# A change to a kernel

A Trainium2 kernel in raw Bass. Each change is traced through the code before it is run; then its result is given, and at the end why.

## The inputs

From the reference program:

~~~python
D_MODEL = 1024
BATCH = 1
SEQ = 2048
DEPTH = 1
DEC_BATCH = 8
DEC_SEQ = 8
PAST_LEN = 16384
PAGE_SIZE = 128
N_META = 16
HEAD_DIM = 64
ATT_HEADS = D_MODEL // HEAD_DIM
KV_HEADS = ATT_HEADS // 4
GQA_GROUP = ATT_HEADS // KV_HEADS
ATT_WIDTH = ATT_HEADS * HEAD_DIM
KV_WIDTH = KV_HEADS * HEAD_DIM
WINDOW = 128
ATT_SCALE = HEAD_DIM ** -0.5
ML_HEADS = 4
ML_WIDTH = D_MODEL
ML_DHEAD = ML_WIDTH // ML_HEADS
CHUNK = 128
ROPE_THETA = 10000.0
RMS_EPS = 1e-6
IN_WIDTHS = (ATT_WIDTH, KV_WIDTH, KV_WIDTH, ATT_WIDTH, ML_WIDTH, ML_WIDTH, ML_WIDTH, ML_WIDTH, ML_WIDTH, ML_HEADS, ML_HEADS, D_MODEL, D_MODEL)
N_IN = sum(IN_WIDTHS)
F_GATE_OFF = sum(IN_WIDTHS[:10])
kernel_name = "hybrid_swa_sink_mlstm_gated_merge_step"
_drawn_inputs = setup_inputs
def setup_inputs(seed: int = 0) -> dict:
    key = jax.random.key(seed)
    ks = jax.random.split(key, 20)
    f32 = jnp.float32
    x_prompt = jax.random.normal(ks[0], (BATCH, SEQ, D_MODEL), f32)
    x_sample = jax.random.normal(ks[1], (DEC_BATCH, DEC_SEQ, D_MODEL), f32)
    cache_win_k = jax.random.normal(ks[2], (DEPTH, DEC_BATCH, WINDOW, KV_HEADS, HEAD_DIM), f32)
    cache_win_v = jax.random.normal(ks[3], (DEPTH, DEC_BATCH, WINDOW, KV_HEADS, HEAD_DIM), f32)
    cache_meta_k = jax.random.normal(ks[4], (DEPTH, DEC_BATCH, N_META, KV_HEADS, HEAD_DIM), f32)
    cache_meta_v = jax.random.normal(ks[5], (DEPTH, DEC_BATCH, N_META, KV_HEADS, HEAD_DIM), f32)
    state_C = 0.05 * jax.random.normal(ks[6], (DEPTH, DEC_BATCH, ML_HEADS, ML_DHEAD, ML_DHEAD), f32)
    state_n = 0.1 * jnp.abs(jax.random.normal(ks[7], (DEPTH, DEC_BATCH, ML_HEADS, ML_DHEAD), f32))
    state_m = jax.random.normal(ks[8], (DEPTH, DEC_BATCH, ML_HEADS), f32)
    meta_tokens = jax.random.normal(ks[9], (N_META, D_MODEL), f32)
    g_pre = 1.0 + 0.05 * jax.random.normal(ks[10], (DEPTH, D_MODEL), f32)
    w_in = jax.random.normal(ks[11], (DEPTH, D_MODEL, N_IN), f32) * (D_MODEL ** -0.5)
    b_in = 0.02 * jax.random.normal(ks[12], (DEPTH, N_IN), f32)
    b_in = b_in.at[:, F_GATE_OFF:F_GATE_OFF + ML_HEADS].add(jnp.linspace(3.0, 6.0, ML_HEADS, dtype=f32))
    sinks = 0.5 * jax.random.normal(ks[13], (DEPTH, ATT_HEADS), f32)
    w_pa = jax.random.normal(ks[14], (DEPTH, ATT_WIDTH, D_MODEL), f32) * (ATT_WIDTH ** -0.5)
    w_pb = jax.random.normal(ks[15], (DEPTH, ML_WIDTH, D_MODEL), f32) * (ML_WIDTH ** -0.5)
    w_out = jax.random.normal(ks[16], (DEPTH, D_MODEL, D_MODEL), f32) * (D_MODEL ** -0.5)
    g_post = 1.0 + 0.05 * jax.random.normal(ks[17], (DEPTH, D_MODEL), f32)
    return {"x_prompt": x_prompt, "x_sample": x_sample,
            "cache_win_k": cache_win_k, "cache_win_v": cache_win_v,
            "cache_meta_k": cache_meta_k, "cache_meta_v": cache_meta_v,
            "state_C": state_C, "state_n": state_n, "state_m": state_m,
            "meta_tokens": meta_tokens, "g_pre": g_pre, "w_in": w_in, "b_in": b_in, "sinks": sinks,
            "w_pa": w_pa, "w_pb": w_pb, "w_out": w_out, "g_post": g_post}
def setup_inputs(seed=0):
    import zlib
    import numpy as np
    out = dict(_drawn_inputs(seed))
    spreads = {}
    factors = {'sinks': 8.0}
    for name, (base, spread) in spreads.items():
        noise = np.random.default_rng([zlib.crc32(name.encode()), seed]).standard_normal(out[name].shape)
        drawn = base * np.exp(spread * noise) if base else spread * noise
        out[name] = __import__('jax').numpy.asarray(drawn.astype(out[name].dtype))
    for name, factor in factors.items():
        out[name] = (out[name] * factor).astype(out[name].dtype)
    return out
~~~

## The kernel

This version passes the check below. Parts that the changes do not touch are left out, as marked.

~~~python
from contextlib import ExitStack
import numpy as np
import concourse.bass as bass
from concourse import mybir
F32 = mybir.dt.float32
F32R = mybir.dt.float32r
ACT = mybir.ActivationFunctionType
ALU = mybir.AluOpType
AX_X = mybir.AxisListType.X
P = 128
D = 1024
KT = D // P
SEQ = 2048
NMETA = 16
NB = 8
DT = 8
S0 = 64
# ... lines 18 to 20 left out
KVH = 4
# ... lines 22 to 25 left out
MH = 4
MD = 256
JD = MD // P
NPT = SEQ // P
NT = NPT + 1
# ... lines 31 to 35 left out
C_VA = C_KA + KVH * HD
C_ZA = C_VA + KVH * HD
# ... lines 38 to 42 left out
C_IF = C_ZM + D
C_GA = C_IF + 2 * MH
# ... lines 45 to 50 stand in the diff
    return [("w_in", c, i * P) for i, c in enumerate(cols)]
def attn_base(n):
# ... lines 53 to 58 left out
def all_chunks():
    chunks, ml, at = [], [], []
# ... lines 61 to 75 left out
    last = np.where(r < NMETA, NMETA - 1, np.where(r < S0, r, S0 + DT * sample_of(r) + DT - 1))
# ... lines 77 to 143 left out
def load_chunk(eng, k, c):
    m, col, _ = k.chunks[c]
# ... lines 146 to 149 left out
    slot = staged(k, c)
    done = k.stage_landed[stage_slot(k, c)]
# ... lines 152 to 157 left out
def run_steps(eng, passes, slot):
    for a in range(passes):
        m0 = NT * a
        head = 3 if a == 0 else 1
        for t in range(head):
            slot(a, t, m0 + t, (m0 + t) % 2, (m0 + t) // 2)
        with eng.Fori(0, (NPT - 1 - head) // 2) as i:
            for t in (head, head + 1):
                m = m0 + t
                slot(a, 2 * i + t, 2 * i + m, m % 2, i + m // 2)
        for t in (NPT - 1, NPT):
            slot(a, t, m0 + t, (m0 + t) % 2, (m0 + t) // 2)
def all_steps(passes, slot):
    for a in range(passes):
        for t in range(NT):
            slot(a, t, NT * a + t, (NT * a + t) % 2, (NT * a + t) // 2)
def is_first(x, bound):
    return isinstance(x, int) and x < bound
def is_last(t):
    return isinstance(t, int) and t == NPT
def prompt_rows(x, t):
    return x[0, (t - 1) * P:t * P] if isinstance(t, int) else x[0, bass.ds((t - 1) * P, P)]
def prelude(nc, k):
    with ExitStack() as ctx:
        def sb(name, shape):
            return ctx.enter_context(nc.sbuf_tensor(name, shape, F32))
        def pb(name):
            return ctx.enter_context(nc.psum_tensor(name, [P, 512], F32))
        def sem(name):
            return k.sem(name)
# ... lines 188 to 226 left out
        p_a = pb("p_a")
        p_b = pb("p_b")
# ... lines 229 to 240 left out
        h_lo = sem("h_lo")
        h_hi = sem("h_hi")
# ... lines 243 to 440 left out
        def _(pe):
# ... lines 442 to 490 left out
            T.matmul(p_b[:, L_M0:L_M0 + MH], seqrow[:, :], smb[:, :], start=True, stop=True).then_inc(g_pe, 1)
# ... lines 492 to 494 left out
            T.transpose(p_a[0:MH * NT, 0:P], k.nm_col[:, :, :], k.ident[:, :]).then_inc(g_pe, 1)
# ... lines 496 to 498 left out
            T.matmul(p_a[:, 384:416], k.ones[:, :], dsel[:, :, :], start=True, stop=True).then_inc(g_pe, 1)
            pe.wait_ge(g_ac, 3)
            T.transpose(p_b[0:MH * NT, 256:256 + P], k.a_col, k.ident[:, :]).then_inc(g_pe, 1)
# ... lines 502 to 507 left out
def act_split_h(nc, k, n, u, landed, projected):
    nc.scalar.wait_ge(k.h_in[u], landed)
    if projected is not None:
        nc.scalar.wait_ge(*projected)
    nc.scalar.activation(k.h_hi[:, u], k.h_raw[:, u], ACT.Copy).then_inc(k.h_hi_ready, 1)
def pool_split_h(nc, k, n, u, projected):
    nc.gpsimd.wait_ge(k.h_hi_ready, n + 1)
    if projected is not None:
# ... lines 516 to 523 stand in the diff
    return last
def mlstm(nc, k):
    A, B, C = 0, 2 * MD, 4 * MD
    with ExitStack() as ctx:
        def sb(name, shape, dt=F32):
            return ctx.enter_context(nc.sbuf_tensor(name, shape, dt))
        def pb(name):
            return ctx.enter_context(nc.psum_tensor(name, [P, 512], F32))
        def sem(name):
            return k.sem(name)
# ... lines 534 to 537 left out
        to = sb("ml_to", [P, MD])
# ... lines 539 to 542 left out
        qkt = sb("ml_qkt", [P, 2 * JD, P])
        qat = sb("ml_qat", [P, JD, P])
        wlog = sb("ml_wlog", [P, P])
        wexp = sb("ml_wexp", [P, P])
        wqk = sb("ml_wqk", [P, P])
        kw = sb("ml_kw", [P, MD])
        cn = sb("ml_cn", [P, 2, JD, MD + 1])
# ... lines 550 to 556 stand in the diff
        nrow = sb("ml_nrow", [NB * MH + MH, MD])
        p_a, p_b, p_c, p_t = pb("ml_pa"), pb("ml_pb"), pb("ml_pc"), pb("ml_pt")
        p_s, p_n, p_u = pb("ml_ps"), pb("ml_pn"), [pb("ml_pu0"), pb("ml_pu1")]
        proj_a, proj_b, proj_c = sem("proj_a"), sem("proj_b"), sem("proj_c")
        qk_ready, vo_ready, z_ready = sem("qk_ready"), sem("vo_ready"), sem("z_ready")
# ... lines 562 to 566 left out
        kw_ready, n_done, u_done, um_done = sem("kw_ready"), sem("n_done"), sem("u_done"), sem("um_done")
        c_ready, den_step, y_ready, y_tr, yt_ready = (sem("c_ready"), sem("den_step"), sem("y_ready"), sem("y_tr"),
                                                      sem("yt_ready"))
# ... lines 570 to 575 stand in the diff
        c_out, n_tr, n_row = sem("c_out"), sem("n_tr"), sem("n_row")
        prep_in, prep_hi, prep_lo, prep_dif = sem("prep_in"), sem("prep_hi"), sem("prep_lo"), sem("prep_dif")
        prep_out = [sem("prep_out0"), sem("prep_out1")]
# ... lines 579 to 584 stand in the diff
            if n < 1 or unit >= N_PASS * KH:
                return ()
            return range(N_PAIR * unit + 2 * part, N_PAIR * unit + (2, 4, 7)[part])
        def split_plan(h, t, part):
            if not isinstance(t, int) or t < NPT - 1:
                return []
            plan = {(NPT - 1, "b"): (0, 1), (NPT - 1, "c"): (2, 3), (NPT - 1, "end"): (4, 5, 6, 7), (NPT, "b"): (8, 9)}
# ... lines 592 to 599 stand in the diff
                              k.b_in[0:1, c + h * MD:c + (h + 1) * MD].to_broadcast([P, MD])).then_inc(bias_in[h % 2], 16)
        @block.sync
        def _(sp):
# ... lines 603 to 620 left out
            def slot(h, t, n, u, half):
                if isinstance(t, int) and t == 0:
                    if h + 1 < MH:
                        if h >= 1:
                            sp.wait_ge(z_ready, NT * h)
# ... lines 626 to 630 left out
                for c in prepared(n - 1):
                    store_prep(c)
                    if c % N_PAIR == N_PAIR - 1 and c + 1 < N_PAIR * N_PASS * KH:
                        load_prep(c // N_PAIR + 1)
                if not is_first(n, 1):
# ... lines 636 to 638 left out
                    sp.dma_start(y_dram(ph, pt), yt[:, 1 - u]).then_inc(y_out[1 - u], 16)
                if not (isinstance(n, int) and n + 2 > last_n):
                    load_rows(n + 2, u)
                if isinstance(n, int) and n == 2:
                    for dst, src in ((k.o_s_wk, k.cache_win_k), (k.o_s_wv, k.cache_win_v)):
                        sp.dma_start(dst[0, :, 0:WIN - DT].rearrange("b w h d -> b (w h d)"),
                                     src[0, :, DT:WIN].rearrange("b w h d -> b (w h d)")).then_inc(shift_out, 16)
# ... lines 646 to 652 stand in the diff
                        sp.dma_start(k.o_s_c[0, b, h].rearrange("(j p) e -> p j e", p=P),
                                     cs[:, b, :, 0:MD]).then_inc(cs_out, 16)
# ... lines 655 to 658 left out
            def y_dram(h, t):
                j = KT + JD * h
                if isinstance(t, int):
                    return k.y_t[t, :, j:j + JD, :]
                return k.y_t[bass.ds(t, 1), :, j:j + JD, :].rearrange("a p j n -> (a p) j n")
            all_steps(MH, slot)
            sp.wait_ge(yt_ready, last_n + 1)
            sp.dma_start(y_dram(MH - 1, NPT), yt[:, last_n % 2]).then_inc(y_out[last_n % 2], 16)
# ... lines 667 to 674 left out
            for s in prep_out:
                sp.wait_ge(s, 16 * N_PAIR * N_PASS * KH // 2)
        @block.scalar
        def _(act):
            for c in (8, 9):
                act_split_chunk(nc, k, c)
            def slot(h, t, n, u, half):
# ... lines 682 to 699 left out
                act.wait_ge(z_ready, n + 1)
# ... lines 701 to 704 left out
                if not is_first(n, 1):
                    act.wait_ge(y_tr, n)
                    if not is_first(n, 3):
                        act.wait_ge(y_out[1 - u], 16 * (half if u else half - 1))
# ... lines 709 to 715 left out
                act_split_h(nc, k, n + 2, u, 16 * (half + 2), (proj_c, n + 1))
                splits(h, t, "end")
            def splits(h, t, part):
                for block_free, count, c in split_plan(h, t, part):
                    act.wait_ge(block_free, count)
                    act_split_chunk(nc, k, c)
            run_steps(act, MH, slot)
            act.wait_ge(y_tr, last_n + 1)
            act.wait_ge(y_out[last_n % 2], 16 * (last_n // 2))
            nc.scalar.activation(yt[:, last_n % 2], p_c[:, MD:2 * MD].rearrange("p (j c) -> p j c", c=P),
# ... lines 726 to 732 stand in the diff
                                   k.state_C[0, b, h].rearrange("(j p) e -> p j e", p=P)).then_inc(cs_in, 16)
# ... lines 734 to 740 stand in the diff
                    prepare(c)
            def prepare(c):
                G = nc.gpsimd
                unit, i = c // N_PAIR, c % N_PAIR
# ... lines 745 to 750 left out
                elif slot == T3:
# ... lines 752 to 768 left out
        def _(dve):
# ... lines 770 to 779 left out
            def evict_b(h, n, u):
# ... lines 781 to 785 left out
                V.tensor_tensor(o[:, u], p_b[:, MD:2 * MD], bias[:, h % 2, B + MD:C], ALU.add).then_inc(vo_ready, 1)
            def evict_c(h, n, u):
                dve.wait_ge(proj_c, n + 1)
                V.tensor_tensor(z[:, u], p_c[:, 0:MD], bias[:, h % 2, C:C + MD], ALU.add).then_inc(z_ready, 1)
# ... lines 790 to 792 left out
            def slot(h, t, n, u, half):
                tile0 = isinstance(t, int) and t == 0
                last = isinstance(t, int) and t == NPT
                more = not (last and h == MH - 1)
                hn = h + 1 if last else h
# ... lines 798 to 803 left out
                if not is_first(n, 1):
                    dve.wait_ge(n_done, n)
                    dve.wait_ge(wexp_ready, n)
                V.tensor_tensor(qat[:, :, :], qkt[:, 0:JD, :], rows[:, u, 1, :].unsqueeze(1).to_broadcast([P, JD, P]),
                                ALU.mult).then_inc(qat_ready, 1)
                V.scalar_tensor_tensor(out=wlog[:, :], in0=rows[:, u, 0, :], scalar=k.g_col[:, h, tc],
                                       in1=k.lmask[:, 0 if tile0 else 1, :], op0=ALU.add,
                                       op1=ALU.min).then_inc(wlog_ready, 1)
# ... lines 812 to 820 stand in the diff
                V.scalar_tensor_tensor(out=zo[:, :], in0=to[:, :], scalar=1.0, in1=z[:, u], op0=ALU.add,
                                       op1=ALU.mult).then_inc(zo_ready, 1)
                dve.wait_ge(s_done, n + 1)
                dve.wait_ge(wexp_ready, n + 1)
                V.scalar_tensor_tensor(out=wqk[:, :], in0=p_s[:, 2 * P:3 * P], scalar=MD ** -0.5, in1=wexp[:, :],
                                       op0=ALU.mult, op1=ALU.mult).then_inc(wqk_ready, 1)
                dve.wait_ge(zo_ready, n + 1)
                V.scalar_tensor_tensor(out=gate[:, :], in0=tz[:, :], scalar=1.0, in1=zo[:, :], op0=ALU.add,
                                       op1=ALU.mult).then_inc(gate_ready, 1)
                splits(h, t, "c")
                if more:
                    evict_c(hn, n + 1, 1 - u)
                if tile0:
                    if h >= 2:
                        dve.wait_ge(c_out, 16 * (h - 1))
                    dve.wait_ge(um_done, h + 1)
# ... lines 837 to 858 stand in the diff
                dve.wait_ge(den_step, 3 * n + 1)
                V.tensor_tensor(den[:, 1:2], p_n[:, MD:MD + 1], den[:, 0:1], ALU.max).then_inc(den_step, 1)
# ... lines 861 to 864 left out
                if not is_first(n, 1):
# ... lines 866 to 872 stand in the diff
                        q = V.scalar_tensor_tensor(out=cn[:, h % 2, j, :], in0=cn[:, h % 2, j, :],
                                                   scalar=k.al_col[:, h, tc], in1=p_u[j][:, 0:MD + 1],
                                                   op0=ALU.mult, op1=ALU.add)
                    q.then_inc(c_ready, 1)
                if last:
# ... lines 878 to 888 stand in the diff
                    dve_split_chunk(nc, k, c)
            run_steps(dve, MH, slot)
# ... lines 891 to 893 left out
        def _(pe):
            T = nc.tensor
# ... lines 896 to 915 stand in the diff
                for j in range(JD):
                    q = T.transpose(p_c[:, MD + j * P:MD + (j + 1) * P], y[:, j * P:(j + 1) * P], k.ident[:, :])
                q.then_inc(y_tr, 1)
            block_a(0, 0, 0, True)
            block_b(0, 0, 0, True)
            block_c(0, 0, 0, True)
            def slot(h, t, n, u, half):
                tile0 = isinstance(t, int) and t == 0
                last = isinstance(t, int) and t == NPT
# ... lines 925 to 931 stand in the diff
                pe.wait_ge(qk_ready, n + 1)
                for j in range(2 * JD):
# ... lines 934 to 940 stand in the diff
                for j in range(JD):
                    q = T.matmul(p_s[:, 2 * P:3 * P], qkt[:, JD + j, :], qkt[:, j, :], start=(j == 0), stop=(j == JD - 1))
                q.then_inc(s_done, 1)
# ... lines 944 to 950 stand in the diff
                    pe.wait_ge(y_ready, n)
                if tile0:
# ... lines 953 to 956 left out
                for j in range(JD):
                    T.matmul(p_n[:, 0:MD + 1], qat[:, j, :], cn[:, h % 2, j, :], start=(j == 0), stop=False)
                T.matmul(p_n[:, 0:MD + 1], wqk[:, :], k.vaug[:, u, :], start=False, stop=True).then_inc(n_done, 1)
                pe.wait_ge(kw_ready, n + 1)
                pe.wait_ge(cs_ready, NB * (h + 1))
# ... lines 962 to 969 stand in the diff
                for j in range(JD):
# ... lines 971 to 1010 stand in the diff
def attention(nc, k):
# ... lines 1012 to 1015 left out
    with ExitStack() as ctx:
        def sb(name, shape, dt=F32):
            return ctx.enter_context(nc.sbuf_tensor("at_" + name, shape, dt))
        def pb(name):
            return ctx.enter_context(nc.psum_tensor("at_bank_" + name, [P, 512], F32))
        def sem(name):
            return k.sem("at_" + name)
# ... lines 1023 to 1073 left out
        p_a, p_b, p_t = pb("pa"), pb("pb"), pb("pt")
# ... lines 1075 to 1077 left out
        proj_a, proj_b = sem("proj_a"), sem("proj_b")
        qkv_ready, z_ready, rab_ready, rot_ready, bias_in = (sem("qkv_ready"), sem("z_ready"), sem("rab_ready"),
# ... lines 1080 to 1082 left out
                                                            sem("exp_ready"), sem("es_ready"))
# ... lines 1084 to 1091 stand in the diff
                                                                sem("vm_ready"), sem("smm_ready"))
        PE_N, DVE_N, ACT_N = 9, 15, 8
        last_m = KVH * NT - 1
# ... lines 1095 to 1100 left out
        def _(sp):
            def load_bias(a):
                for c, width, at in ((C_QA, W, QC), (C_KA, HD, KC), (C_VA, HD, VC), (C_ZA, W, ZC)):
                    src = k.b_in[0:1, c + a * width:c + (a + 1) * width]
                    sp.dma_start(bias[:, a % 2, at:at + width], src.to_broadcast([P, width])).then_inc(bias_in, 16)
# ... lines 1106 to 1125 left out
            def slot(a, t, m, u, half):
                nxt = isinstance(t, int) and t >= NPT - 1
                load_h(sp, k, BASE + m + 2, u, t - (NPT - 1) + (a + 1) // KVH if nxt else t + 2, True)
                if isinstance(t, int) and t == 0 and a + 1 < KVH:
                    sp.wait_ge(z_ready, m + 1)
# ... lines 1131 to 1135 left out
                if not is_first(m, 1):
                    prev = (a - 1, NPT) if isinstance(t, int) and t == 0 else (a, t - 1)
                    sp.wait_ge(yt_ready, m)
                    sp.dma_start(y_dram(*prev), yt[:, 1 - u]).then_inc(y_out[1 - u], 16)
                if isinstance(t, int) and t == 0 and a + 1 == KVH:
                    sp.wait_ge(k.w_lo_ready, len(k.chunks))
                    sp.wait_ge(k.w_hi_ready, len(k.chunks))
                    sp.wait_ge(proj_a, m)
                    sp.wait_ge(proj_b, m)
# ... lines 1145 to 1156 stand in the diff
                        sp.dma_start(om[0, 0, :, a], kvo[0:NMETA, j]).then_inc(kv_out, 16)
                        for b in range(NB):
                            sp.dma_start(osm[0, b, WIN - DT:, a], kvo[S0 + DT * b:S0 + DT * (b + 1), j]).then_inc(kv_out, 16)
                    if a + 1 < KVH:
                        load_chunk(sp, k, k.AT[a] + 5 + STG)
                if isinstance(t, int) and t == NPT:
                    sp.wait_ge(kvo_ready, 4 * a + 4)
                    for j, o in enumerate((k.o_p_wk, k.o_p_wv)):
                        sp.dma_start(o[0, 0, :, a], kvo[:, j]).then_inc(kv_out, 16)
# ... lines 1166 to 1174 stand in the diff
        @block.gpsimd
        def _(pool):
            nc.gpsimd.memset(vs[:, :, :], 0.0).then_inc(setup, 1)
            nc.gpsimd.memset(kt[:, :], 0.0).then_inc(setup, 1)
            nc.gpsimd.memset(smm[:, :, :], 0.0).then_inc(setup, 1)
            pool.wait_ge(setup, 3)
            def keep_v(a, t, m, u):
# ... lines 1182 to 1184 left out
                if isinstance(m, int) and m % NT == 0 and m:
                    pool.wait_ge(kvo_ready, 4 * a)
                v = qkv[:, VC:ZC]
                nc.gpsimd.tensor_tensor(vs[:, key_slot(a, u), :], v, k.ones[:, 0:HD], ALU.mult).then_inc(v_ready, 1)
            keep_v(0, 0, 0, 0)
            def slot(a, t, m, u, half):
                last = isinstance(t, int) and t == NPT
                tile0 = isinstance(t, int) and t == 0
                if not (is_last(t) and a == KVH - 1):
                    pool_split_h(nc, k, BASE + m + 2, u, (proj_a, m + 1))
                if tile0 or last:
                    first = 4 * a + (2 if last else 0)
                    if first:
                        pool.wait_ge(kv_out, 16 * (a * (2 * NB + 4) + (2 * NB + 2 if last else 0)))
# ... lines 1199 to 1206 left out
        def _(act):
            def slot(a, t, m, u, half):
                tile0 = isinstance(t, int) and t == 0
# ... lines 1210 to 1274 left out
        def _(dve):
# ... lines 1276 to 1325 left out
            def slot(a, t, m, u, half):
                tile0 = isinstance(t, int) and t == 0
# ... lines 1328 to 1438 left out
        def _(pe):
# ... lines 1440 to 1446 left out
            def block_b(a, m, u, new):
                if new:
                    pe.wait_ge(k.w_hi_ready, k.AT[a] + 5)
                    pe.wait_ge(k.w_lo_ready, k.AT[a] + 5)
                ready(a, m, u, z_ready)
                project(nc, p_b[:, 0:W], k.h_hi[:, u], k.h_lo[:, u], k, attn_base(a) + ZC, W).then_inc(proj_b, 1)
            def block_a(a, m, u):
                ready(a, m, u, qkv_ready)
                project(nc, p_a[:, 0:ZC], k.h_hi[:, u], k.h_lo[:, u], k, attn_base(a), ZC).then_inc(proj_a, 1)
# ... lines 1456 to 1463 left out
            def slot(a, t, m, u, half):
                tile0 = isinstance(t, int) and t == 0
# ... lines 1466 to 1509 left out
                for g in range(GRP):
                    pe.wait_ge(pt_ready, (GRP + 1) * m + g + 1)
                    o = p_o[:, g * HD:(g + 1) * HD]
                    T.matmul(o, pt[:, g, 0:P], vs[:, 0, :], start=(g == 0), stop=False,
                             skip_group_check=True)
# ... lines 1515 to 1520 left out
            def samples(a, m, u):
# ... lines 1522 to 1549 left out
                for i in range(2):
# ... lines 1551 to 1554 left out
                    T.matmul(o[:, cols], spt[:, i, 2 * P:], vs[:, key_slot(a, m % 2), :], start=False, stop=False,
                             skip_group_check=True)
# ... lines 1557 to 1573 left out
N_PASS = 5
GA, PA, GB, PB, OUT = range(N_PASS)
N_ITEM = 1 + NPT // 2
N_PAIR_ITEMS = N_ITEM - 1
N_SINGLE, N_PAIR = 4, 7
# ... lines 1579 to 1621 left out
def block_slots():
    at, spare = [list(range(N_PAIR))], [N_PAIR, N_PAIR + 1]
    for s in range(1, N_PASS):
        old = at[-1]
        at.append([old[FORMER[b]] if b in FORMER else spare[(B11, T1).index(b)] for b in range(N_PAIR)])
        spare = [old[B11], old[B21]]
    return at
SLOT_AT = block_slots()
# ... lines 1630 to 1632 left out
    if slot in SINGLE_SLOT:
# ... lines 1634 to 1636 left out
    if slot in FORMER:
        return last_use(s - 1, FORMER[slot])
    return last_use(s - 2, (B11, B21)[(B11, T1).index(slot)]) if s > 1 else None
def load_count(s, slot):
    at = SLOT_AT[s][slot]
    return (64 if at == 6 else 32) * sum(SLOT_AT[r].count(at) for r in range(1, s + 1))
def load_begins(s, slot, part):
    if slot in FORMER:
        return first_product(N_ITEM * s) + LOAD_AT[slot][part]
    return first_product(N_ITEM * (s - 1) + 2) + 2 * (slot == T1) + part
def load_block(eng, k, s, slot, part, w_rest, landed):
    at = SLOT_AT[s][slot]
    src, rows = k.w_split[s, slot, :, part], slice(KH * part, KH * (part + 1))
    if at == 6:
        for i in range(2):
            eng.dma_start(k.w_all[:, i, rows, 2 * LW:W_COLS].bitcast(F32),
                          src[:, :, i * (LW // 2):(i + 1) * (LW // 2)]).then_inc(landed, 16)
    elif 2 <= at < 6:
        eng.dma_start(k.w_all[:, at % 2, rows, (at // 2 - 1) * LW:(at // 2) * LW].bitcast(F32), src).then_inc(landed, 16)
    else:
        eng.dma_start((k.w_early[:, at, part] if at < 2 else w_rest[:, at - 7, part]).bitcast(F32), src).then_inc(landed, 16)
def tail(nc, k):
    with ExitStack() as ctx:
        def sb(name, shape, dt=F32):
            return ctx.enter_context(nc.sbuf_tensor("tl_" + name, shape, dt))
        def pb(name):
            return ctx.enter_context(nc.psum_tensor("tl_bank_" + name, [P, 512], F32))
        def sem(name):
            return k.sem("tl_" + name)
# ... lines 1666 to 1736 left out
        def c_free(eng, g, row):
# ... lines 1738 to 1746 left out
            elif h // N_ITEM in STORING:
# ... lines 1748 to 1751 left out
        def _(sp):
            def load_weights(s, slot, part):
                if freed_by(s, slot) is not None:
                    sp.wait_ge(prod, freed_by(s, slot))
# ... lines 1756 to 1761 stand in the diff
                src = (k.h_t[t:t + n], k.y_t[t:t + n, :, 0:KT], k.h_t[t:t + n], k.y_t[t:t + n, :, KT:2 * KT],
                       k.m_t[t:t + n])[s]
                sp.dma_start(raw[g % 2][:, 0:n], src.rearrange("a p j n -> p a j n")).then_inc(raw_in[g % 2], 16)
            def load_bias(col):
                sp.dma_start(bias[:, 0:D], k.b_in[0:1, col:col + D].to_broadcast([P, D])).then_inc(bias_in, 16)
            def load_e(g, row):
# ... lines 1768 to 1770 left out
                elif n > 1:
                    sp.wait_ge(scaled[row], n - 1)
                if s == OUT:
                    if t == 0:
                        sp.dma_start(e[S0:P, 0], k.x_sample.rearrange("b t d -> (b t) d")).then_inc(e_in[0], 16)
                    else:
                        sp.dma_start(e[:, row], k.x_prompt[0, (t - 1) * P:t * P]).then_inc(e_in[row], 16)
                else:
                    wait_stored(sp, g - N_ITEM, row)
                    sp.dma_start(e[:, row], (k.ga_t if s == PA else k.gb_t)[t]).then_inc(e_in[row], 16)
# ... lines 1781 to 1811 left out
            for q in range(Q_ALL + 8):
# ... lines 1813 to 1858 left out
                if g is not None and g > N_ITEM * OUT:
                    load_e(g, 0)
                g = ended(q - 5, 1)
                if g is not None and g // N_ITEM == OUT:
                    store(g, 1)
                g = ended(q - 6, 1)
                if g is not None and g // N_ITEM == PB:
                    store(g, 1)
                g = begun(q - 7)
                if g is not None and g > N_ITEM * OUT and not is_single(g):
                    load_e(g, 1)
# ... lines 1870 to 1875 stand in the diff
            def make_sums(g, which):
                n = sums_before(g)
                if g:
                    pool.wait_ge(raw_in[g % 2], raw_count(g))
                if is_single(g):
                    if which == 0:
                        pool.wait_ge(a_lo, split_count(first_product(g - 1) + P5 + 1))
                        G.tensor_tensor(sums[:, 0], raw_block(g, 0, 0), raw_block(g, 0, 1),
                                        ALU.add).then_inc(sums_ready, 1)
                    return
                before, pair_before = first_product(g - 1), g > 0 and not is_single(g - 1)
                if which == 0:
                    if g:
                        pool.wait_ge(a_lo, split_count(before + (P5 if pair_before else 1) + 1))
                    G.tensor_tensor(sums[:, 0], raw_block(g, 1, 0), raw_block(g, 1, 1),
                                    ALU.add).then_inc(sums_ready, 1)
# ... lines 1892 to 1953 left out
        def _(act):
            A = nc.scalar
# ... lines 1956 to 2051 left out
        def _(dve):
            V = nc.vector
            def split_operand(q):
                g, j = N_ITEM * place(q)[0] + place(q)[1], place(q)[2]
                dve.wait_ge(a_hi, split_count(q + 1))
                hi = a_part(q, 0).bitcast(F32)
# ... lines 2058 to 2066 left out
            def evict_single(g, j):
                s, par = g // N_ITEM, g % 2
                bank = (bank_x if j == 3 else bank_z)[par]
# ... lines 2070 to 2158 left out
        def _(pe):
# ... lines 2160 to 2170 left out
            def product(q):
# ... lines 2172 to 2175 left out
                at = SLOT_AT[s][slot]
# ... lines 2177 to 2182 left out
                if is_single(g):
                    bank, fresh = (bank_z if j < 2 else bank_x)[par], j in (0, 2)
# ... lines 2185 to 2188 left out
                else:
                    bank = {P1: bank_x, P2: bank_x, P5: bank_z, P3: bank_z, P6: bank_y, P7: bank_y, P4: bank_y}[j][par]
# ... lines 2191 to 2205 left out
                for t in range(KH):
                    hi, lo = a_part(q, 0)[:, t, :], a_part(q, 1)[:, t, :]
                    T.matmul(bank_of(bank, at), hi, w_row(at, 0, t), start=fresh and t == 0, stop=False,
                             skip_group_check=True)
                    T.matmul(bank_of(bank, at), hi, w_row(at, 1, t), start=False, stop=False, skip_group_check=True)
                    last = T.matmul(bank_of(bank, at), lo, w_row(at, 0, t), start=False, stop=t == KH - 1,
                                    skip_group_check=True)
# ... lines 2213 to 2219 left out
def hybrid_layer(nc, k):
    with ExitStack() as ctx:
        def sb(name, shape, dt=F32):
            return ctx.enter_context(nc.sbuf_tensor(name, shape, dt))
        def sem(name):
            return ctx.enter_context(nc.semaphore(name))
        k.sem = sem
# ... lines 2227 to 2235 left out
        k.gb_t = nc.dram_tensor("gb_t", [NT, P, D], F32).ap()
# ... lines 2237 to 2242 stand in the diff
        with nc.sbuf_tensor("stage", [P, STG, KT, P], F32) as k.stage, nc.sbuf_tensor("prep_raw", [P, 4, LW], F32) as k.prep_raw:
# ... lines 2244 to 2249 left out
        k.h_hi = k.a_all[:, 0].rearrange("p (u i) j n -> p u (i j) n", u=2)
        k.h_lo = k.a_all[:, 1].rearrange("p (u i) j n -> p u (i j) n", u=2)
# ... lines 2252 to 2264 left out
        def sb(name, shape, dt=F32):
            return ctx.enter_context(nc.sbuf_tensor(name, shape, dt))
# ... lines 2267 to 2272 left out
        k.al_smp = sb("al_smp", [P, NB, MH])
        k.n0_col = sb("n0_col", [P, JD, NB * MH])
        k.vaug = sb("vaug", [P, 2, MD + 1])
# ... lines 2276 to 2287 left out
    k.sem = mixer_sem
    with ExitStack() as ctx:
        def sb(name, shape, dt=F32):
            return ctx.enter_context(nc.sbuf_tensor(name, shape, dt))
# ... lines 2292 to 2294 left out
    k.sem = stage_sem
# ... lines 2296 to 2341 left out
~~~

## The check

Each version is built for the chip and then run in the instruction-level simulator with its race detector on. The run must end, and the outputs must be finite and agree with the reference within bounds. A version can fail by a data race, a semaphore race, a deadlock, NaN or inf, wrong values, a read of memory that it has not written, or a refusal by the build. The simulator fills memory that was never written with NaN and refuses most reads of bytes that still belong to an earlier tile. The race detector takes semaphore waits and drains, with what follows from them, as order. Queue order serves between TensorE's matmuls and transposes, except in the row-tile case below; on another engine it does not order a compute instruction's write after an earlier compute instruction's read, whatever the distance. It also counts as data races, when nothing orders them, two engines on one PSUM bank and 32-partition quadrant, reads included; two matmuls from different row tiles of one tiling mode into one bank and quadrant; and two Pool instructions in which different Q7 cores both read or both write the same 16 partitions, the cores being counted from each operand's start partition. A wait on an engine's compute instruction covers its earlier compute instructions. Most reads of SBUF or PSUM bytes last written under another tensor's name are refused, padding included.

## Change 1, to the kernel above

~~~diff
--- before.py
+++ after.py
@@ -45,6 +45,7 @@
 C_GB = C_GA + D
 N_IN = C_GB + D
 W_COLS = 5 * MD
+QZ_DIAG = JD * NB * DT + 2 * DT
 STG = 4
 def mlstm_chunks(h):
     cols = [c + h * MD + j * P for c in (C_QM, C_KM, C_VM, C_OM, C_ZM) for j in range(MD // P)]
@@ -516,8 +517,10 @@
         nc.gpsimd.wait_ge(*projected)
     nc.gpsimd.tensor_tensor(k.h_lo[:, u], k.h_raw[:, u], k.h_hi[:, u].bitcast(F32),
                             ALU.subtract).then_inc(k.h_lo_ready, 1)
-def project(nc, out, hi, lo, k, col, n):
+def project(nc, out, hi, lo, k, col, n, between=None):
     for j in range(KT):
+        if between is not None:
+            between(j)
         nc.tensor.matmul(out, hi[:, j], k.w_hi[:, j, col:col + n], start=(j == 0), stop=False)
         nc.tensor.matmul(out, hi[:, j], k.w_lo[:, j, col:col + n], start=False, stop=False)
         last = nc.tensor.matmul(out, lo[:, j], k.w_hi[:, j, col:col + n], start=False, stop=(j == KT - 1))
@@ -550,7 +553,7 @@
         den = sb("ml_den", [P, 3])
         y = sb("ml_y", [P, MD])
         yt = sb("ml_yt", [P, 2, JD, P])
-        qz = sb("ml_qz", [P, NB, JD, NB * DT])
+        qz = sb("ml_qz", [P, NB * QZ_DIAG])
         kwz = sb("ml_kwz", [P, NB, MD])
         cs = sb("ml_cs", [P, NB, JD, MD + 1])
         nout = sb("ml_nout", [P, JD, NB * MH + MH])
@@ -570,6 +573,7 @@
         y_out = [sem("y_out0"), sem("y_out1")]
         bias_in = [sem("bias_in0"), sem("bias_in1")]
         qz_ready, kwz_ready, us_done, cs_ready = sem("qz_ready"), sem("kwz_ready"), sem("us_done"), sem("cs_ready")
+        us_half, cs_half = sem("us_half"), sem("cs_half")
         qz_clear = sem("qz_clear")
         ncol_ready, nout_ready = sem("ncol_ready"), sem("nout_ready")
         cs_in, cs_out, shift_out = sem("cs_in"), sem("cs_out"), sem("shift_out")
@@ -579,6 +583,11 @@
         prep_raw = k.prep_raw
         prep_split = k.w_early[:, 1, 1].rearrange("p (u a) n -> p u a n", u=2)
         last_n = MH * NT - 1
+        own_rows = qz[:, :].rearrange("p (b x) -> p b x", x=QZ_DIAG)[:, :, 0:JD * NB * DT].rearrange(
+            "p b (j y) -> p b j y", y=NB * DT)[:, :, :, 0:DT]
+        def qz_rows(b, j):
+            at = (QZ_DIAG - DT) * b + NB * DT * j
+            return qz[:, at:at + NB * DT]
         block = ctx.enter_context(nc.Block())
         def prepared(n):
             unit, part = (n - 1) // 3, (n - 1) % 3
@@ -592,8 +601,6 @@
             chunks = 10 if h + 1 < MH else 5
             return [((proj_a, proj_b, proj_c)[c // 4], NT * (h + 1), k.ML[h] + 10 + c)
                     for c in plan.get((t, part), ()) if c < chunks]
-        def sample_banks(b):
-            return p_u if b % 2 else [p_a, p_b]
         def load_bias(eng, h):
             for i, c in enumerate((C_QM, C_KM, C_VM, C_OM, C_ZM)):
                 eng.dma_start(bias[:, h % 2, i * MD:(i + 1) * MD],
@@ -646,7 +653,7 @@
                 if isinstance(t, int) and t == NPT - 1 and h + 1 < MH:
                     for c in (8, 9):
                         load_chunk(sp, k, k.ML[h] + 10 + c)
-                if isinstance(t, int) and t == 0:
+                if isinstance(t, int) and t == 1:
                     for b in range(NB):
                         c = NB * h + b
                         sp.wait_ge(cs_ready, c + 1)
@@ -726,7 +733,7 @@
                                  ACT.Copy, scale=0.25).then_inc(yt_ready, 1)
         @block.gpsimd
         def _(pool):
-            nc.gpsimd.memset(qz[:, :, :, :], 0.0).then_inc(qz_clear, 1)
+            nc.gpsimd.memset(qz[:, :], 0.0).then_inc(qz_clear, 1)
             def load_states(h):
                 for b in range(NB):
                     pool.dma_start(cs[:, b, :, 0:MD],
@@ -734,7 +741,8 @@
             load_states(0)
             def slot(h, t, n, u, half):
                 pool_split_h(nc, k, n + 2, u, (proj_c, n + 1))
-                if isinstance(t, int) and t == 0 and h + 1 < MH:
+                if isinstance(t, int) and t == 4 and h + 1 < MH:
+                    pool.wait_ge(nout_ready, 2 * h + 1)
                     pool.wait_ge(cs_out, 16 * NB * (h + 1))
                     load_states(h + 1)
                 for c in prepared(n):
@@ -812,9 +820,10 @@
                 if tile0:
                     dve.wait_ge(qat_ready, n + 1)
                     dve.wait_ge(qz_clear, 1)
-                    for b in range(NB):
-                        q = V.tensor_copy(qz[:, b, :, DT * b:DT * (b + 1)], qat[:, :, S0 + DT * b:S0 + DT * (b + 1)])
-                    q.then_inc(qz_ready, 1)
+                    V.tensor_copy(own_rows, qat[:, :, S0:P].rearrange("p j (b t) -> p b j t", t=DT)).then_inc(qz_ready, 1)
+                    if h:
+                        dve.wait_ge(nout_ready, 2 * (h - 1) + 1)
+                    V.tensor_copy(cs[:, :, :, MD], n0_head(h)).then_inc(ncol_ready, 1)
                 if more:
                     evict_b(hn, n + 1, 1 - u)
                 dve.wait_ge(tanh_ready, n + 1)
@@ -837,22 +846,6 @@
                     for j in range(JD):
                         q = V.tensor_copy(cn[:, h % 2, j, :], p_u[j][:, 0:MD + 1])
                     q.then_inc(c_ready, 1)
-                    for b in range(NB):
-                        c = NB * h + b
-                        if b == 0:
-                            for bb in range(2):
-                                ncol(NB * h + bb)
-                        dve.wait_ge(us_done, c + 1)
-                        for j in range(JD):
-                            q = V.scalar_tensor_tensor(out=cs[:, b, j, :], in0=cs[:, b, j, :],
-                                                       scalar=k.al_smp[:, b, h:h + 1],
-                                                       in1=sample_banks(b)[j][:, 0:MD + 1],
-                                                       op0=ALU.mult, op1=ALU.add)
-                        q.then_inc(cs_ready, 1)
-                        if b + 2 < NB:
-                            ncol(c + 2)
-                        dve.wait_ge(cs_ready, c + 1)
-                        V.tensor_copy(nout[:, :, b * MH + h], cs[:, b, :, MD]).then_inc(nout_ready, 1)
                 dve.wait_ge(n_done, n + 1)
                 V.tensor_scalar(den[:, 0:1], p_n[:, MD:MD + 1], -1.0, k.em_col[:, h, tc], ALU.mult,
                                 ALU.max).then_inc(den_step, 1)
@@ -866,7 +859,18 @@
                     dve.wait_ge(y_tr, n)
                 V.scalar_tensor_tensor(out=y[:, :], in0=p_n[:, 0:MD], scalar=den[:, 2:3], in1=gate[:, :],
                                        op0=ALU.mult, op1=ALU.mult).then_inc(y_ready, 1)
-                if not tile0:
+                if tile0:
+                    for b in range(NB):
+                        c = NB * h + b
+                        for j in range(JD):
+                            dve.wait_ge(us_done if j else us_half, c + 1)
+                            V.scalar_tensor_tensor(out=cs[:, b, j, :], in0=cs[:, b, j, :],
+                                                   scalar=k.al_smp[:, b, h:h + 1], in1=p_u[j][:, 0:MD + 1],
+                                                   op0=ALU.mult, op1=ALU.add).then_inc(cs_ready if j else cs_half, 1)
+                    dve.wait_ge(cs_half, NB * (h + 1))
+                    dve.wait_ge(cs_ready, NB * (h + 1))
+                    V.tensor_copy(nout_head(h), cs[:, :, :, MD]).then_inc(nout_ready, 1)
+                else:
                     dve.wait_ge(u_done, n + 1)
                     dve.wait_ge(c_ready, n)
                     for j in range(JD):
@@ -878,11 +882,10 @@
                     dve.wait_ge(c_ready, n + 1)
                     V.tensor_copy(nout[:, :, NB * MH + h], cn[:, h % 2, :, MD]).then_inc(nout_ready, 1)
                 splits(h, t, "end")
-            def ncol(c):
-                b, h = c % NB, c // NB
-                if h:
-                    dve.wait_ge(nout_ready, (NB + 1) * (h - 1) + b + 1)
-                V.tensor_copy(cs[:, b, :, MD], k.n0_col[:, :, b * MH + h]).then_inc(ncol_ready, 1)
+            def n0_head(h):
+                return k.n0_col[:, :, :].rearrange("p j (b m) -> p b j m", m=MH)[:, :, :, h]
+            def nout_head(h):
+                return nout[:, :, 0:NB * MH].rearrange("p j (b m) -> p b j m", m=MH)[:, :, :, h]
             def splits(h, t, part):
                 for block_free, count, c in split_plan(h, t, part):
                     dve.wait_ge(block_free, count)
@@ -896,20 +899,21 @@
             def weights(h, done):
                 pe.wait_ge(k.w_hi_ready, k.ML[h] + done)
                 pe.wait_ge(k.w_lo_ready, k.ML[h] + done)
-            def proj_ab(h, n, u, bank, col, width, done, free, nchunks):
+            def proj_ab(h, n, u, bank, col, width, done, free, nchunks, between=None):
                 if nchunks is not None:
                     weights(h, nchunks)
                 pe.wait_ge(k.h_hi_ready, n + 1)
                 pe.wait_ge(k.h_lo_ready, n + 1)
                 if not is_first(n, 1):
                     pe.wait_ge(free, n)
-                project(nc, bank[:, 0:width], k.h_hi[:, u], k.h_lo[:, u], k, col, width).then_inc(done, 1)
-            def block_a(h, n, u, new):
-                proj_ab(h, n, u, p_a, A, 2 * MD, proj_a, qk_ready, 4 if new else None)
-            def block_b(h, n, u, new):
-                proj_ab(h, n, u, p_b, B, 2 * MD, proj_b, vo_ready, 8 if new else None)
-            def block_c(h, n, u, new):
-                proj_ab(h, n, u, p_c, C, MD, proj_c, z_ready, 10 if new else None)
+                project(nc, bank[:, 0:width], k.h_hi[:, u], k.h_lo[:, u], k, col, width,
+                        between).then_inc(done, 1)
+            def block_a(h, n, u, new, between=None):
+                proj_ab(h, n, u, p_a, A, 2 * MD, proj_a, qk_ready, 4 if new else None, between)
+            def block_b(h, n, u, new, between=None):
+                proj_ab(h, n, u, p_b, B, 2 * MD, proj_b, vo_ready, 8 if new else None, between)
+            def block_c(h, n, u, new, between=None):
+                proj_ab(h, n, u, p_c, C, MD, proj_c, z_ready, 10 if new else None, between)
             def y_transposed(n):
                 pe.wait_ge(y_ready, n + 1)
                 pe.wait_ge(z_ready, n + 2)
@@ -925,7 +929,9 @@
                 more = not (last and h == MH - 1)
                 hn = h + 1 if last else h
                 if more:
-                    block_a(hn, n + 1, 1 - u, last)
+                    block_a(hn, n + 1, 1 - u, last, (lambda j: state_updates(h, j)) if t == 1 else None)
+                if t == 1:
+                    pe.sem_inc(u_done, 1)
                 if not is_first(n, 1):
                     y_transposed(n - 1)
                     pe.wait_ge(qkt_ready, n)
@@ -934,7 +940,7 @@
                     q = T.transpose(p_t[:, j * P:(j + 1) * P], qk[:, j * P:(j + 1) * P], k.ident[:, :])
                 q.then_inc(qk_tr, 1)
                 if more:
-                    block_b(hn, n + 1, 1 - u, last)
+                    block_b(hn, n + 1, 1 - u, last, (lambda j: sample_rows(h, n, j - 3)) if tile0 else None)
                 pe.wait_ge(qkt_ready, n + 1)
                 if not is_first(n, 1):
                     pe.wait_ge(wqk_ready, n)
@@ -944,7 +950,7 @@
                 if more:
                     if not is_first(n, 1):
                         pe.wait_ge(yt_ready, n)
-                    block_c(hn, n + 1, 1 - u, last)
+                    block_c(hn, n + 1, 1 - u, last, (lambda j: sample_rows(h, n, 5 + j) if j < 3 else None) if tile0 else None)
                 pe.wait_ge(wqk_ready, n + 1)
                 pe.wait_ge(vo_ready, n + 1)
                 if not is_first(n, 1):
@@ -962,8 +968,21 @@
                 for j in range(JD):
                     q = T.matmul(p_u[j][:, 0:MD + 1], kw[:, j * P:(j + 1) * P], k.vaug[:, u, :], start=True, stop=True)
                 q.then_inc(u_done, 1)
+            def sample_rows(h, n, b):
+                if not 0 <= b < NB:
+                    return
+                if b == 0:
+                    pe.wait_ge(qz_ready, h + 1)
+                    pe.wait_ge(ncol_ready, h + 1)
+                    pe.wait_ge(cs_in, 16 * NB * (h + 1))
+                    if h:
+                        pe.wait_ge(y_ready, n)
+                for j in range(JD):
+                    T.matmul(p_n[S0:P, 0:MD + 1], qz_rows(b, j), cs[:, b, j, :], start=(b == 0 and j == 0), stop=False,
+                             skip_group_check=True)
             def mixed_tile(h, n, u):
-                T.matmul(p_n[:, 0:MD + 1], wqk[:, :], k.vaug[:, u, :], start=True, stop=False, skip_group_check=True)
+                T.matmul(p_n[:, 0:MD + 1], wqk[:, :], k.vaug[:, u, :], start=False, stop=True,
+                         skip_group_check=True).then_inc(n_done, 1)
                 pe.wait_ge(kw_ready, n + 1)
                 if h >= 1:
                     pe.wait_ge(c_ready, n)
@@ -971,40 +990,25 @@
                     q = T.matmul(p_u[j][:, 0:MD + 1], kw[0:NMETA, j * P:(j + 1) * P], k.vaug[0:NMETA, u, :],
                                  start=True, stop=True)
                 q.then_inc(um_done, 1)
-                pe.wait_ge(qz_ready, h + 1)
-                for b in range(NB):
-                    c = NB * h + b
-                    pe.wait_ge(cs_in, 16 * NB * (h + 1))
-                    pe.wait_ge(ncol_ready, c + 1)
-                    for j in range(JD):
-                        q = T.matmul(p_n[S0:P, 0:MD + 1], qz[:, b, j, :], cs[:, b, j, :], start=False,
-                                     stop=(b == NB - 1 and j == JD - 1), skip_group_check=True)
-                    if b == NB - 1:
-                        q.then_inc(n_done, 1)
-                    pe.wait_ge(kwz_ready, c + 1)
+            def state_updates(h, b):
+                c, n = NB * h + b, NT * h
+                pe.wait_ge(n_done, n + 1)
+                pe.wait_ge(kwz_ready, c + 1)
+                for j in range(JD):
                     if b == 0:
-                        pe.wait_ge(qk_ready, n + 2)
-                        pe.wait_ge(vo_ready, n + 2)
-                    elif b == 1:
                         pe.wait_ge(c_ready, n + 1)
                     else:
-                        pe.wait_ge(cs_ready, c - 1)
-                    for j in range(JD):
-                        q = T.matmul(sample_banks(b)[j][:, 0:MD + 1], kwz[S0:P, b, j * P:(j + 1) * P], k.vaug[S0:P, u, :],
-                                     start=True, stop=True)
-                        if j == JD - 1:
-                            q.then_inc(us_done, 1)
-                pe.wait_ge(us_done, NB * (h + 1))
-                pe.wait_ge(cs_ready, NB * (h + 1) - 1)
-                pe.sem_inc(u_done, 1)
-            run_steps(pe, MH, slot)
+                        pe.wait_ge(cs_ready if j else cs_half, c)
+                    T.matmul(p_u[j][:, 0:MD + 1], kwz[S0:P, b, j * P:(j + 1) * P], k.vaug[S0:P, n % 2, :],
+                             start=True, stop=True).then_inc(us_done if j else us_half, 1)
+            all_steps(MH, slot)
             pe.wait_ge(y_ready, last_n + 1)
             pe.wait_ge(yt_ready, last_n)
             for j in range(JD):
                 q = T.transpose(p_c[:, MD + j * P:MD + (j + 1) * P], y[:, j * P:(j + 1) * P], k.ident[:, :])
             q.then_inc(y_tr, 1)
             pe.wait_ge(qkt_ready, last_n + 1)
-            pe.wait_ge(nout_ready, (NB + 1) * MH)
+            pe.wait_ge(nout_ready, 2 * MH)
             for j in range(JD):
                 q = T.transpose(p_t[0:NB * MH + MH, j * P:(j + 1) * P], nout[:, j, :], k.ident[:, :])
             q.then_inc(n_tr, 1)
@@ -1084,8 +1088,8 @@
         den_step, p_tr, pt_ready, o_done = sem("den_step"), sem("p_tr"), sem("pt_ready"), sem("o_done")
         zt_ready, gate_ready, y_ready, y_tr, yt_ready = (sem("zt_ready"), sem("gate_ready"), sem("y_ready"), sem("y_tr"),
                                                         sem("yt_ready"))
-        y_out = [sem("y_out0"), sem("y_out1")]
-        omask_ready, kvo_ready, kv_out, setup = sem("omask_ready"), sem("kvo_ready"), sem("kv_out"), sem("setup")
+        y_out, kv_out = k.at_y_out, k.at_kv_out
+        omask_ready, kvo_ready, setup = sem("omask_ready"), sem("kvo_ready"), sem("setup")
         smp_pe, smp_dve, smp_act = sem("smp_pe"), sem("smp_dve"), sem("smp_act")
         waited, early_in = sem("waited"), sem("early_in")
         sink_done, sink_ready, rep_done, vm_ready, smm_ready = (sem("sink_done"), sem("sink_ready"), sem("rep_done"),
@@ -1145,12 +1149,6 @@
                     for slot in range(4):
                         for part in range(2):
                             load_block(sp, k, 0, slot, part, None, early_in)
-                if is_last(t) and a + 1 == KVH:
-                    sp.wait_ge(proj_a, m + 1)
-                    sp.wait_ge(proj_b, m + 1)
-                    for slot in range(4, N_PAIR):
-                        for part in range(2):
-                            load_block(sp, k, 0, slot, part, None, k.late_in)
                 if isinstance(t, int) and t == 0:
                     sp.wait_ge(kvo_ready, 4 * a + 2)
                     for j, (om, osm) in enumerate(((k.o_p_mk, k.o_s_wk), (k.o_p_mv, k.o_s_wv))):
@@ -1166,9 +1164,11 @@
             run_steps(sp, KVH, slot)
             sp.wait_ge(yt_ready, last_m + 1)
             sp.dma_start(y_dram(KVH - 1, NPT), yt[:, last_m % 2]).then_inc(y_out[last_m % 2], 16)
-            for s in y_out:
-                sp.wait_ge(s, 16 * (last_m + 1) // 2)
-            sp.wait_ge(kv_out, 16 * KVH * (2 * NB + 4))
+            sp.wait_ge(proj_a, last_m + 1)
+            sp.wait_ge(proj_b, last_m + 1)
+            for slot in range(4, N_PAIR):
+                for part in range(2):
+                    load_block(sp, k, 0, slot, part, None, k.late_in)
             sp.wait_ge(early_in, 32 * 4)
             sp.wait_ge(k.h_lo_ready, (MH + KVH) * NT + 1)
             sp.wait_ge(k.h_in[1], 16 * ((MH + KVH) * NT // 2 + 1))
@@ -1756,6 +1756,9 @@
                 load_block(sp, k, s, slot, part, w_rest, w_in[SLOT_AT[s][slot]])
             def load_raw(g):
                 s, t, n = g // N_ITEM, tile_rows(g)[0], len(tile_rows(g))
+                if g == N_ITEM * PA:
+                    for y_out in k.at_y_out:
+                        sp.wait_ge(y_out, 16 * KVH * NT // 2)
                 if s == OUT:
                     sp.wait_ge(mt_out[0], 16 * (row_order(g, n - 1) + 1))
                     sp.wait_ge(mt_out[1], 16 * (row_order(g, n - 1) + 1))
@@ -1870,6 +1873,7 @@
             wait_stored(sp, G_ALL - 1, 0)
             wait_stored(sp, G_ALL - 2, 1)
             sp.wait_ge(single_out, 16 * 3)
+            sp.wait_ge(k.at_kv_out, 16 * KVH * (2 * NB + 4))
         @block.gpsimd
         def _(pool):
             G = nc.gpsimd
@@ -2237,6 +2241,7 @@
         k.pa_t = nc.dram_tensor("pa_t", [NT, P, D], F32).ap()
         k.m_t = nc.dram_tensor("m_t", [NT, P, KT, P], F32).ap()
         k.late_in = sem("late_in")
+        k.at_y_out, k.at_kv_out = [sem("at_y_out0"), sem("at_y_out1")], sem("at_kv_out")
         k.w_split = nc.dram_tensor("w_split", [N_PASS, N_PAIR, P, 2, KH, LW], F32).ap()
         k.weights = (k.w_in[:, C_GA:C_GA + D], k.w_pa, k.w_in[:, C_GB:C_GB + D], k.w_pb, k.w_out)
         k.ident = sb("ident", [P, P])
~~~

### Trace

1. Inventory, in diff order.
 - `QZ_DIAG` = 2·8·8 + 16 = 144.
 - `project`, `proj_ab` and `block_a/b/c` gain a `between` callback.
 - `qz` goes from 1024 to 1152 floats per partition.
 - `us_half` and `cs_half` are new semaphores. `own_rows` and `qz_rows` are new views of `qz`. `sample_banks` is removed.
 - SP stores `cs` at t == 1. Pool reloads `cs` at t == 4.
 - DVE fills `qz` and the `cs` column MD with one copy each. Its sample updates move after `y`, and the sample columns of `nout` are written once per head.
 - PE puts the sample rows into blocks b and c of tile 0, and the state updates into block a of t == 1. `u_done` is raised there. PE now runs `all_steps`.
 - The attention's `y_out` and `kv_out` become outer semaphores. Their waits at the end of attention go; SP waits on `at_y_out` in `load_raw` at g == N_ITEM*PA and on `at_kv_out` at the end of the tail. The late weight loads move after `run_steps`.

2. `qz` geometry. `qz_rows(b, j)` starts at 136b + 64j and is 64 wide. The own block sits at 144b + 64j, which is window column 8b, as needed. Could another block fall inside a window? For j = 1 the window starts at 136b + 64, and the j = 0 block ends at 144b + 8. At b = 7 these are 1016 and 1016, so they only touch. The j = 1 block of b−1 ends at 144b − 72, below 136b for every b ≤ 7. The block of b+1 starts at 144b + 144, past 136b + 128. The last window ends at 1080 of 1152. All other bytes come from the memset, ordered by `qz_clear`. Both sides of the copy have shape p, b, j, t. Growth is 512 bytes.

3. Column MD. `n0_head(h)` and `cs[:, :, :, MD]` are both [P, 8, 2]. The overwrite for head h waits for `nout_ready` 2(h−1)+1. Counts per head are one at tile 0 and one at the last tile: 1, 2, 3, ..., 8, so 2·MH matches the final PE wait.

4. Does t == 4 or t == 1 exist as an int? In `run_steps` 4 would be symbolic. Pool calls `prepared(n)`, which compares n and uses it in `range`, so its steps must be unrolled already. SP prints `all_steps`, and PE now has it too. DVE tests t only for tile 0 and the last two tiles.

5. Sample rows. Block b's callback gives j−3, hence b = 0..4; block c's gives b = 5, 6, 7. b = 0 waits for `qz_ready`, `ncol_ready`, `cs_in` and, for h > 0, `y_ready` n. DVE fills `qz` after `qat`, whose input comes from the `qk_tr` transposes ahead of block b, and before `evict_b`. No cycle appears.

6. Written-bits. The first sample matmul has start=True on `p_n[S0:P]`, clearing quadrants 2 and 3 only. By the Trainium skill's PSUM page the zero region covers only the written quadrants. Then the `wqk` matmul runs on all 128 partitions with start=False. Rows 64 to 127 add correctly. Rows 0 to 63 keep older bits: for h = 1 they add to head 0's last tile, so they are wrong there. Do those rows matter? Tile 0 holds meta rows 0..15, padding, and samples from 64. The final residual loads only `e[S0:P, 0]`, prompt rows start at tile 1, and tile 0 is a single item in the tail, so it is not paired with another tile. The recurrent state comes from `p_u`, not `p_n`. The values stay finite for h ≥ 1. For h = 0 the result depends on the bank's bits: clear means overwrite. The prelude's use of that bank is left out, so a residual risk of NaN remains.

7. State updates, h = 0. b = 0 waits for `n_done` 1, `kwz_ready` 1 and `c_ready` 1, then writes `p_u[0]` (`us_half` 1) and `p_u[1]` (`us_done` 1). DVE reads bank 0 after `us_half` 1 and raises `cs_half` to 1. PE's b = 1 waits for `cs_half` 1, then `cs_ready` 1. At b = 7 the waits are 7 and 7. The next writers of `p_u` wait for `cs_ready` 8, which covers DVE's earlier j = 0 read. Every head repeats this with an offset of 8 in the `us`, `cs` and `kwz` counts.

8. `pe.sem_inc(u_done, 1)` is a sequencer step, with the b = 7 matmuls possibly in flight. Could `vaug` of tile 0 be overwritten? The writer handles tile NT·h+2 and needs its block b projection, later on PE than the updates. `kw[0:16]` was read by the um matmuls, and `c_ready` n+1 follows `um_done`. All `kwz_ready` counts are waited for before the increment. Closed for these buffers; the line writing `kwz` for the next head is left out.

9. Cycle at t = 1: SP waits for `yt_ready`, ACT for `y_tr`, PE for the `cs` counts, DVE for `us_half`. DVE's loop stands at the end of its slot 0, where tile 1's p_a eviction is already done: the old code waited for that same `qk_ready` n+2 inside the slot. Pool at t = 4 waits for `cs_out`, issued by SP at t = 1. It drains.

10. Late loads. Both projections are waited for at `last_m + 1`, as before. The moved semaphores are created in the outer scope before use.

11. Removed waits at the end of attention: both `y_out` at 16·34 and `kv_out` at 16·4·20. The last `yt` store is issued right after `yt_ready`, and the last two `kvo` stores in slot NPT. Pool's last `kv_out` wait is 16·(60 + 18) = 1248, against a final 1280, so those two stores are never waited for within attention. The remaining SP waits are `proj_a`, `proj_b`, `early_in`, `h_lo_ready` and `h_in[1]`; none counts these stores. The Trainium skill's DMA page says completion is not FIFO per issuing engine, and only the full semaphore count shows a DMA finished; the loads that `early_in` and `h_in` count were issued before these stores, so they prove nothing about them.

12. What protects the source bytes? `yt` and the attention's other `sb` tensors are in its ExitStack and are released. The tail then allocates `tl_` tensors in freed space: bias, `e`, `sums`, `w_rest` and others. SP's wait for `at_y_out` comes at g = N_ITEM·PA = 9, one pass into the tail, and protects the DRAM read of `y_t`. The `at_kv_out` wait is the tail's last line. So these two waits do not order a tail write over `kvo` with the store's read, and a pass-GA write over `yt` likewise. `w_rest` alone holds blocks 7 and 8 and is loaded from pass GA on. The addresses are in left-out lines, so the overlap is probable, not proven.

13. Weighing. The mLSTM rearrangement closes in counts and banks. The stale rows of step 6 land in discarded rows. The sharpest exposure is the unfinished DMA reads of `yt` and `kvo` against the tail's first writes into reused SBUF. The forecast is a data race, with a pass left open if the layout keeps those bytes apart.

Verdict before the run: it fails with a data race (chance of passing: 46 in 100).

### Result

The version read memory that it had not written, or went out of bounds.

~~~text
RuntimeError: Attempt to read data for psum tensor ml_pn (id: 12) accessed memory that's potentially conflicting with
  - p_b (line 186, 
~~~

## Trying a fix

Step 6 found it: for h = 0, the `wqk` matmul with `start=False` adds in rows 0 to 63 of `ml_pn` onto bytes last written under the prelude's `p_b`. The message is cut after `line 186`. Those quadrants need their own `start=True`, after the sample rows.

~~~diff
--- before.py
+++ after.py
@@ -982,5 +982,7 @@
                              skip_group_check=True)
             def mixed_tile(h, n, u):
-                T.matmul(p_n[:, 0:MD + 1], wqk[:, :], k.vaug[:, u, :], start=False, stop=True,
+                T.matmul(p_n[0:S0, 0:MD + 1], wqk[:, 0:S0], k.vaug[:, u, :], start=True, stop=True,
+                         skip_group_check=True)
+                T.matmul(p_n[S0:P, 0:MD + 1], wqk[:, S0:P], k.vaug[:, u, :], start=False, stop=True,
                          skip_group_check=True).then_inc(n_done, 1)
                 pe.wait_ge(kw_ready, n + 1)
~~~

Rows 0 to 63 are now overwritten in every head, while `start=True` there clears only quadrants 0 and 1, so the sample sums in rows 64 to 127 survive. Both matmuls contract over all 128 partitions, and `n_done` still rises once, on the later one. The remaining risk is a fault that this one hid: the attention's unfinished `yt` and `kvo` stores from steps 11 and 12, whose overlap with the tail rests on addresses not printed. Chance of passing: 66 in 100.

The patched version passed the check.

The run confirms that starting rows 0 to 63 separately closes the refused read and leaves the simulator's values correct; the patched version was not run on a chip. It cures the fault, adding no wait. It costs one more matmul per head's tile 0 and keeps the sample rows in blocks b and c. The race detector reported nothing on the `yt` and `kvo` stores that the forecast named as the remaining risk.

## Why change 1 failed

The rule is in the Trainium skill's PSUM page: a starting matmul clears the written-bits only in the quadrants it writes. Before the change, `mixed_tile` opened each head with a `wqk` matmul on all 128 rows and `start=True`, so the later sample rows met no old bits.

On a chip the same add onto old contents would occur without an error (PSUM page). Whether rows 0 to 63 of tile 0 reach an output is not settled by printed lines.

The trace in hindsight. Step 6 stated the right mechanism, "Rows 0 to 63 keep older bits", then asked only whether those rows' values matter. It granted head 1 a wrong sum as harmless and put head 0 down as a residual NaN risk. The check's own rule, "Most reads of SBUF or PSUM bytes last written under another tensor's name are refused, padding included", makes head 0's accumulate itself a failure where those bits are set, whatever becomes of the rows. Step 13 repeated the dismissal.

The step also said that the prelude's use of the bank was left out. The printed code does not show which prelude tensor shares the bank of `ml_pn`; only the message names `p_b`. For `p_b`, however, the printed prelude shows `T.matmul(p_b[:, L_M0:L_M0 + MH], ... start=True` on every partition and a transpose into `p_b[0:MH * NT, 256:256 + P]`. Written-bits left in quadrants 0 and 1 under an old name were therefore a possibility to weigh as a refused read.

The suspicion that decided the forecast, in steps 11 to 13, was the `yt` and `kvo` stores not waited for before the tail. The forecast of a data race from them named the wrong fault. The patched version has the same waits there, and its run with the race detector on passed. The step's counts of 1248 and 1280 stand, but the overlap that step 12 called probable was not shown.

To carry over. When matmuls of one accumulation group are reordered, check that each 32-partition quadrant the later ones accumulate into has first been written by a matmul with the start flag, be it one for all quadrants or one for each part. Where a quadrant has not, and its written-bits may be set, treat the accumulate as a read of old bytes, even if those rows seem to be discarded.
